# S5 output stage: PSUM bank split and matmul order in y_unit, with its evacuation copies

A Trainium2 kernel in Tile, reviewed for correctness before it was run.

## The reference

~~~python
import math
import jax, jax.numpy as jnp
from jax import lax
import numpy as np
D_MODEL = 1024
BATCH = 1
SEQ = 512
DEPTH = 1
SSM_WIDTH = D_MODEL
SSM_GROUP = 16
SSM_GROUPS = SSM_WIDTH // SSM_GROUP
SSM_STATE = 64
SSM_CHUNK = 128
DT_MIN = 1e-3
DT_MAX = 1e-1
HEAD_DIM = 64
HEADS_PER_GROUP = D_MODEL // 128
DILATED_GROUPS = ((128, 1), (512, 4), (2048, 16))
N_DIL = len(DILATED_GROUPS)
ATTN_WIDTH = HEADS_PER_GROUP * HEAD_DIM
QKV_WIDTH = N_DIL * ATTN_WIDTH
ROPE_DIM = HEAD_DIM // 4
ROPE_THETA = 500000.0
Q_BLOCK = 128
NEG_INF = -1e30
EPS = 1e-6
SPLITS = (SSM_WIDTH, SSM_WIDTH, QKV_WIDTH, QKV_WIDTH, QKV_WIDTH, ATTN_WIDTH, D_MODEL, D_MODEL)
IN_WIDTH = sum(SPLITS)
kernel_name = "hybrid_s5_dilated_attn_gated_block"
def rms_norm(x, w):
    xf = x.astype(jnp.float32)
    y = xf * lax.rsqrt(jnp.mean(xf * xf, axis=-1, keepdims=True) + EPS)
    return y * w.astype(jnp.float32)
def apply_partial_rope(x, positions):
    half = ROPE_DIM // 2
    inv_freq = ROPE_THETA ** (-jnp.arange(0, ROPE_DIM, 2, dtype=jnp.float32) / ROPE_DIM)
    ang = positions.astype(jnp.float32)[..., None] * inv_freq
    cos = jnp.cos(ang)[:, :, None, None, :]
    sin = jnp.sin(ang)[:, :, None, None, :]
    x1 = x[..., :half]
    x2 = x[..., half:ROPE_DIM]
    return jnp.concatenate([x1 * cos - x2 * sin, x2 * cos + x1 * sin, x[..., ROPE_DIM:]], axis=-1)
def _complex_diag_combine(e1, e2):
    a1r, a1i, b1r, b1i = e1
    a2r, a2i, b2r, b2i = e2
    ar = a2r * a1r - a2i * a1i
    ai = a2r * a1i + a2i * a1r
    br = a2r * b1r - a2i * b1i + b2r
    bi = a2r * b1i + a2i * b1r + b2i
    return (ar, ai, br, bi)
def s5_branch(u, lam_re, lam_im, log_dt, b_re, b_im, c_re, c_im, d_skip, w_glu):
    f32 = jnp.float32
    uf = u.astype(f32)
    lr, li = lam_re.astype(f32), lam_im.astype(f32)
    dt = jnp.exp(log_dt.astype(f32))[:, None]
    mag = jnp.exp(lr * dt)
    ab_re = mag * jnp.cos(li * dt)
    ab_im = mag * jnp.sin(li * dt)
    den = lr * lr + li * li
    nr = ab_re - 1.0
    f_re = (nr * lr + ab_im * li) / den
    f_im = (ab_im * lr - nr * li) / den
    br, bi = b_re.astype(f32), b_im.astype(f32)
    bb_re = f_re[..., None] * br - f_im[..., None] * bi
    bb_im = f_re[..., None] * bi + f_im[..., None] * br
    cr, ci = c_re.astype(f32), c_im.astype(f32)
    bsz, length, _ = u.shape
    n_chunks = length // SSM_CHUNK
    uc = uf.reshape(bsz, n_chunks, SSM_CHUNK, SSM_GROUPS, SSM_GROUP).transpose(1, 0, 2, 3, 4)
    def chunk_step(carry, u_c):
        h0_re, h0_im = carry
        bu_re = jnp.einsum('blgp,gnp->blgn', u_c, bb_re)
        bu_im = jnp.einsum('blgp,gnp->blgn', u_c, bb_im)
        a_re = jnp.broadcast_to(ab_re, bu_re.shape)
        a_im = jnp.broadcast_to(ab_im, bu_im.shape)
        pa_re, pa_im, hs_re, hs_im = lax.associative_scan(
            _complex_diag_combine, (a_re, a_im, bu_re, bu_im), axis=1)
        h_re = hs_re + pa_re * h0_re[:, None] - pa_im * h0_im[:, None]
        h_im = hs_im + pa_re * h0_im[:, None] + pa_im * h0_re[:, None]
        y = jnp.einsum('blgn,gpn->blgp', h_re, cr) - jnp.einsum('blgn,gpn->blgp', h_im, ci)
        return (h_re[:, -1], h_im[:, -1]), y
    zeros = jnp.zeros((bsz, SSM_GROUPS, SSM_STATE), f32)
    _, y = lax.scan(chunk_step, (zeros, zeros), uc)
    y = y.transpose(1, 0, 2, 3, 4).reshape(bsz, length, SSM_WIDTH)
    y = y + d_skip.astype(f32) * uf
    g = jax.nn.gelu(y)
    return g * jax.nn.sigmoid(g @ w_glu.astype(f32))
def dilated_attention(q, k, v):
    bsz, length = q.shape[0], q.shape[1]
    n_blocks = length // Q_BLOCK
    scale = 1.0 / math.sqrt(HEAD_DIM)
    k_groups = [k[:, :, g] for g in range(N_DIL)]
    v_groups = [v[:, :, g] for g in range(N_DIL)]
    def one_block(i):
        t = i * Q_BLOCK + jnp.arange(Q_BLOCK)
        q_blk = lax.dynamic_slice_in_dim(q, i * Q_BLOCK, Q_BLOCK, axis=1)
        outs, lses = [], []
        for g, (window, dil) in enumerate(DILATED_GROUPS):
            j = jnp.arange(window // dil + 1)
            idx = t[:, None] - dil * j[None, :]
            valid = idx >= 0
            idxc = jnp.maximum(idx, 0)
            kg = k_groups[g][:, idxc]
            vg = v_groups[g][:, idxc]
            s = jnp.einsum('bqhd,bqjhd->bqhj', q_blk[:, :, g], kg) * scale
            s = jnp.where(valid[None, :, None, :], s, NEG_INF)
            lse = jax.nn.logsumexp(s, axis=-1)
            p = jnp.exp(s - lse[..., None])
            outs.append(jnp.einsum('bqhj,bqjhd->bqhd', p, vg))
            lses.append(lse)
        w = jax.nn.softmax(jnp.stack(lses), axis=0)
        return jnp.einsum('gbqh,gbqhd->bqhd', w, jnp.stack(outs))
    o = lax.map(one_block, jnp.arange(n_blocks))
    return o.transpose(1, 0, 2, 3, 4).reshape(bsz, length, HEADS_PER_GROUP * HEAD_DIM)
def setup_inputs(seed: int = 0) -> dict:
    key = jax.random.key(seed)
    ks = jax.random.split(key, 20)
    f32 = jnp.float32
    x = jax.random.normal(ks[0], (BATCH, SEQ, D_MODEL), f32)
    start = jax.random.randint(ks[1], (BATCH, 1), 0, 1024, dtype=jnp.int32)
    positions = (start + jnp.arange(SEQ, dtype=jnp.int32)[None, :]).astype(jnp.int32)
    norm_w = 1.0 + 0.02 * jax.random.normal(ks[2], (DEPTH, D_MODEL), f32)
    w_in = jax.random.normal(ks[3], (DEPTH, D_MODEL, IN_WIDTH), f32) * D_MODEL ** -0.5
    n_idx = jnp.arange(SSM_STATE, dtype=f32)
    lam_re = -0.5 + 0.01 * jax.random.normal(ks[4], (DEPTH, SSM_GROUPS, SSM_STATE), f32)
    lam_im = math.pi * n_idx + 0.01 * jax.random.normal(ks[5], (DEPTH, SSM_GROUPS, SSM_STATE), f32)
    log_dt = jax.random.uniform(ks[6], (DEPTH, SSM_GROUPS), f32, math.log(DT_MIN), math.log(DT_MAX))
    b_scale = (2.0 * SSM_GROUP) ** -0.5
    b_re = jax.random.normal(ks[7], (DEPTH, SSM_GROUPS, SSM_STATE, SSM_GROUP), f32) * b_scale
    b_im = jax.random.normal(ks[8], (DEPTH, SSM_GROUPS, SSM_STATE, SSM_GROUP), f32) * b_scale
    c_scale = (2.0 * SSM_STATE) ** -0.5
    c_re = jax.random.normal(ks[9], (DEPTH, SSM_GROUPS, SSM_GROUP, SSM_STATE), f32) * c_scale
    c_im = jax.random.normal(ks[10], (DEPTH, SSM_GROUPS, SSM_GROUP, SSM_STATE), f32) * c_scale
    d_skip = jax.random.normal(ks[11], (DEPTH, SSM_WIDTH), f32)
    w_glu = jax.random.normal(ks[12], (DEPTH, SSM_WIDTH, SSM_WIDTH), f32) * SSM_WIDTH ** -0.5
    q_norm_w = 1.0 + 0.02 * jax.random.normal(ks[13], (DEPTH, N_DIL, HEAD_DIM), f32)
    k_norm_w = 1.0 + 0.02 * jax.random.normal(ks[14], (DEPTH, N_DIL, HEAD_DIM), f32)
    w_ssm_out = jax.random.normal(ks[15], (DEPTH, SSM_WIDTH, D_MODEL), f32) * SSM_WIDTH ** -0.5
    w_attn_out = jax.random.normal(ks[16], (DEPTH, ATTN_WIDTH, D_MODEL), f32) * ATTN_WIDTH ** -0.5
    w_o = jax.random.normal(ks[17], (DEPTH, D_MODEL, D_MODEL), f32) * D_MODEL ** -0.5
    return {"x": x, "positions": positions, "norm_w": norm_w, "w_in": w_in,
            "lam_re": lam_re, "lam_im": lam_im, "log_dt": log_dt,
            "b_re": b_re, "b_im": b_im, "c_re": c_re, "c_im": c_im,
            "d_skip": d_skip, "w_glu": w_glu, "q_norm_w": q_norm_w, "k_norm_w": k_norm_w,
            "w_ssm_out": w_ssm_out, "w_attn_out": w_attn_out, "w_o": w_o}
def reference(x, positions, norm_w, w_in, lam_re, lam_im, log_dt, b_re, b_im, c_re, c_im,
              d_skip, w_glu, q_norm_w, k_norm_w, w_ssm_out, w_attn_out, w_o):
    f32 = jnp.float32
    bsz, length, _ = x.shape
    offsets = np.cumsum(SPLITS)[:-1].tolist()
    for layer in range(DEPTH):
        h = rms_norm(x, norm_w[layer])
        proj = h @ w_in[layer].astype(f32)
        u_s, z_s, q, k, v, z_a, r_s, r_a = jnp.split(proj, offsets, axis=-1)
        y_s = s5_branch(u_s, lam_re[layer], lam_im[layer], log_dt[layer], b_re[layer], b_im[layer],
                        c_re[layer], c_im[layer], d_skip[layer], w_glu[layer])
        y_s = (y_s * jax.nn.silu(z_s)) @ w_ssm_out[layer].astype(f32)
        head_shape = (bsz, length, N_DIL, HEADS_PER_GROUP, HEAD_DIM)
        q = rms_norm(q.reshape(head_shape), q_norm_w[layer][None, None, :, None, :])
        k = rms_norm(k.reshape(head_shape), k_norm_w[layer][None, None, :, None, :])
        v = v.reshape(head_shape)
        q = apply_partial_rope(q, positions)
        k = apply_partial_rope(k, positions)
        y_a = dilated_attention(q, k, v)
        y_a = (y_a * jax.nn.silu(z_a)) @ w_attn_out[layer].astype(f32)
        m = jax.nn.sigmoid(r_s) * y_s + jax.nn.sigmoid(r_a) * y_a
        x = (x.astype(f32) + m @ w_o[layer].astype(f32)).astype(x.dtype)
    return x
_drawn_inputs = setup_inputs
def setup_inputs(seed=0):
    import zlib
    import numpy as np
    out = dict(_drawn_inputs(seed))
    spreads = {}
    factors = {'norm_w': 8.0,
     'lam_re': 64.0,
     'lam_im': 64.0,
     'log_dt': 64.0,
     'b_re': 64.0,
     'b_im': 64.0,
     'c_re': 64.0,
     'c_im': 64.0,
     'q_norm_w': 8.0,
     'k_norm_w': 8.0}
    for name, (base, spread) in spreads.items():
        noise = np.random.default_rng([zlib.crc32(name.encode()), seed]).standard_normal(out[name].shape)
        drawn = base * np.exp(spread * noise) if base else spread * noise
        out[name] = __import__('jax').numpy.asarray(drawn.astype(out[name].dtype))
    for name, factor in factors.items():
        out[name] = (out[name] * factor).astype(out[name].dtype)
    return out
~~~

## The kernel before

This version failed with a data race:

~~~text
PsumBankConflict: PSUM bank conflict (core 0): PE WRITE(yps_1953) and the earlier PE WRITE(yps_1953) both use PSUM bank 4, partitions 64-95, and nothing orders them: the earlier instruction is PE instruction #1074 and engine PE is only synchronized with PE instructions through #1043. PSUM collision: two Tensor Engine matmuls from different row tiles (stationary operands at SBUF partitions 0 and 64, tiling mode 64x64) write the same PSUM bank quadrant (partitions 64-127 and 64-127) without ordering. The PE array runs different row tiles of one tiling mode concurrently; on trn2 this is NRT error 1004 (PSUM_COLLISION) at 4 or more fp32 columns per matmul and silently wrong sums at 1-2 columns. Order the two with a semaphore wait, or put them on different banks. (neuron-cc's scheduler fences such pairs, in a pass concourse does not run; Tile serializes the accesses to each PSUM bank.)
Prior Instruction I-1958 :  PE Matmult wait:S[DVE_49]>=315 out=[dt.float32@yps_1953_set+32768:[[512, 64], [1, 64]]] in=[dt.float32@ab_523_set:[[4096, 64], [1, 64]], dt.float32@Xs_215_set:[[4096, 64], [1, 64]]] start_tensor_calc=False stop_tensor_calc=False tile_size=(64, 64) tile_position=(0, 64) 
Current Instruction I-1959 :  PE Matmult out=[dt.float32@yps_1953_set+32832:[[512, 64], [1, 64]]] in=[dt.float32@ab_523_set+262144:[[4096, 64], [1, 64]], dt.float32@Xs_215_set+262144:[[4096, 64], [1, 64]]] start_tensor_calc=False stop_tensor_calc=False tile_size=(64, 64) tile_position=(64, 64) 
~~~

Parts that the change does not touch are left out, as marked.

~~~python
import math
from contextlib import ExitStack
import numpy as np
import concourse.bass as bass
import concourse.tile as tile
from concourse import mybir
from concourse.masks import make_identity
from concourse._compat import with_exitstack
F32 = mybir.dt.float32
F32R = mybir.dt.float32r
I32 = mybir.dt.int32
AF = mybir.ActivationFunctionType
ALU = mybir.AluOpType
AX = mybir.AxisListType
PSUM = bass.MemoryType.PSUM
DRAM = bass.MemoryType.DRAM
P = 128
D = 1024
S = 512
KT = D // P
NB = S // P
G = 64
N = 64
Q = 16
T = 8
C = S // T
NJ = 8
NI = C // NJ
HD = 64
NP = 4
NG = 3
U0, ZS0, Q0, K0, V0, ZA0, RS0, RA0 = 0, 1024, 2048, 3584, 5120, 6656, 7168, 8192
EPS = 1e-6
BIG = 1e30
MAGIC = 12582912.0
# ... lines 36 to 38 left out
GELU_C = 0.7978845608028654
# ... lines 40 to 43 left out
PI_LO = float(np.nextafter(np.float32(math.pi), np.float32(0)))
INV_FREQ = [float(np.float32(np.float64(500000.0) ** np.float64(np.float32(-2.0 * i / 16.0)))) for i in range(8)]
@with_exitstack
def tile_hybrid_block(ctx: ExitStack, tc: tile.TileContext, x, positions, norm_w, w_in, lam_re, lam_im,
                      log_dt, b_re, b_im, c_re, c_im, d_skip, w_glu, q_norm_w, k_norm_w, w_ssm_out,
                      w_attn_out, w_o, out, dbg=None):
    nc = tc.nc
    pe, act, dve, pool, sp = nc.tensor, nc.scalar, nc.vector, nc.gpsimd, nc.sync
    dbg = dbg or {}
    cst = ctx.enter_context(tc.tile_pool(name="cst", bufs=1))
    wp = ctx.enter_context(tc.tile_pool(name="wp", bufs=3))
    big = ctx.enter_context(tc.tile_pool(name="big", bufs=1))
    tmp = ctx.enter_context(tc.tile_pool(name="tmp", bufs=6))
    sml = ctx.enter_context(tc.tile_pool(name="sml", bufs=2))
    dram = ctx.enter_context(tc.tile_pool(name="dram", bufs=1, space=DRAM))
    ps_first = ExitStack()
    ps_p = ps_first.enter_context(tc.tile_pool(name="ps_p", bufs=3, space=PSUM))
    ps_g = ps_first.enter_context(tc.tile_pool(name="ps_g", bufs=5, space=PSUM))
    scr_t = big.tile([P, 4096], F32, name="scr", tag="s4")
    scr_o = [0]
    def scr(shape, dtype=F32):
# ... lines 65 to 71 left out
        elif len(shape) == 4:
            v = v.rearrange("p (a b c) -> p a b c", b=shape[2], c=shape[3])
        return v if dtype == F32 else v.bitcast(dtype)
    def bank(name):
        return ps_g.tile([P, 512], F32, name=name, tag="g")
    def t2k(name, dtype=F32):
        return tmp.tile([P, 512], dtype, name=name, tag="t2k")
# ... lines 79 to 92 left out
    def mm3(o, lh, ll, rh, rl, first, last):
        pe.matmul(o, lh, rh, start=first, stop=False, skip_group_check=True)
        pe.matmul(o, lh, rl, start=False, stop=False, skip_group_check=True)
        pe.matmul(o, ll, rh, start=False, stop=last, skip_group_check=True)
    plan, loaded, look = [], [], 2
    n_ra = 2
    lo_w = [dve]
    def section(w, k0, k1, *cols):
        return [w[0][k0 * P:k1 * P, c:c + n] for c, n in cols]
    def cm_spec(w, c0, kts=KT):
        return (section(w, 0, kts, (c0, P)), kts, P)
    def tok_spec(w, *cols):
        return [(section(w, 4 * h, 4 * h + 4, *cols), 4, 256) for h in range(2)]
    def wide_spec(w, *cols):
        return [(section(w, 2 * h, 2 * h + 2, *cols), 2, 512) for h in range(4)]
    for c in range(KT):
        plan.append(cm_spec(w_in, U0 + c * P))
# ... lines 110 to 120 left out
    def head(base, g, hp):
        return (base + g * 512 + hp * P, P)
    for hp in range(NP):
        plan += wide_spec(w_in, head(Q0, 0, hp), head(K0, 0, hp), head(Q0, 1, hp), head(K0, 1, hp))
# ... lines 125 to 140 left out
    def get_w():
        i = taken[0]
        taken[0] += 1
        prefetch(i + 1 + look)
        return loaded[i]
    def load_w(srcs, kts, cols):
        raw = wp.tile([P, kts, cols], F32, name="w_raw", tag="w_raw", bufs=2)
# ... lines 148 to 150 left out
        hi = wp.tile([P, kts, cols], F32R, name="w_hi", tag="w_hi")
        lo = wp.tile([P, kts, cols], F32R, name="w_lo", tag="w_lo")
        split(hi, lo, raw, lo_eng=lo_w[0])
        return hi, lo
    def cm_unit(rh, rl, kts=KT):
        hi, lo = get_w()
        ps = ps_p.tile([P, 512], F32, name="pj", tag="pj")
        for k in range(kts):
            mm3(ps, hi[:, k], lo[:, k], rh[:, k], rl[:, k], k == 0, k == kts - 1)
        return ps
    ident = cst.tile([P, P], F32, name="ident")
    make_identity(nc, ident)
    nw8 = big.tile([KT, P], F32, name="nw8", tag="s7a")
    act.dma_start(nw8, norm_w[0].rearrange("(k p) -> k p", p=P))
    nwc = cst.tile([P, KT], F32, name="nwc")
    nps = bank("nps")
    pe.transpose(nps[:, 0:KT], nw8, ident[:KT, :KT])
    dve.tensor_copy(nwc, nps[:, 0:KT])
    x_all = big.tile([P, NB, D], F32, name="x_all", tag="s3")
# ... lines 170 to 177 left out
    hT_hi = cst.tile([P, KT, S], F32R, name="hT_hi")
    hT_lo = cst.tile([P, KT, S], F32R, name="hT_lo")
# ... lines 180 to 184 left out
    junk = big.tile([P, D], F32, name="junk", tag="s6a")
    for h in range(2):
# ... lines 187 to 196 left out
        for q in range(KT // 2):
            ps = bank("hps")
            pv = ps.rearrange("p (k r i) -> p k r i", k=2, r=2)
            for r in range(2):
                for k in range(2):
                    kk = 2 * q + k
                    pe.transpose(pv[:, k, r], x_t[2 * h + r][:, kk * P:(kk + 1) * P], ident)
            for k in range(2):
                kk, t = 2 * q + k, slice(256 * h, 256 * h + 256)
# ... lines 206 to 211 left out
    ud = dram.tile([8, Q, 8, T, C], F32, name="ud")
    Xs = big.tile([P, 2, G // 2, NI, NJ], F32, name="Xs", tag="s2")
    Xsv = Xs.rearrange("p a g i j -> p a g (i j)")
    def load_u(j, Uj=None):
        if Uj is None:
            Uj = t2k("Uj")
        sp.dma_start(Uj, ud[j].rearrange("q g s c -> s q g c"))
        return Uj.rearrange("p (g c) -> p g c", g=8)
    def coef(dst, p0, a1, a2, n0, n1, t, eng):
        n, ng = n1 - n0, dst.shape[1]
# ... lines 222 to 229 left out
    def u_unit(j, ps=None):
        if ps is None:
            ps = cm_unit(hT_hi, hT_lo)
        uT = t2k("uT")
        act.copy(uT.rearrange("p (h r i j) -> p r j i h", h=2, r=4, i=NI), ps.rearrange("p (r j i h) -> p r j i h", r=4, h=2, i=NI))
        sp.dma_start(ud[j].rearrange("q g s c -> g q (s c)"), uT)
    def w_unit(j):
# ... lines 237 to 240 left out
        W = big.tile([P, 8, P], F32, name="W", tag=("s6a", "s6b")[j % 2])
        for h in range(2):
            ps = bank("wps")
            for g in range(4):
                pe.transpose(ps[:, g * P:(g + 1) * P], ba[:, h, g].rearrange("p k q -> p (k q)"), ident)
            act.copy(W[:, 4 * h:4 * h + 4].rearrange("p g n -> p (g n)"), ps)
        return W
    def x_unit(j, W):
        Uj = load_u(j)
        ps = bank("xps")
        pv = ps.rearrange("p (a g c) -> p a g c", a=2, g=4)
        for g in range(4):
            for a in range(2):
                for h in range(2):
                    pe.matmul(pv[64 * h:64 * h + 64, a, g, :], W[:, 4 * a + g, 64 * h:64 * h + 64], Uj[:, 2 * g + h, :],
                              start=True, stop=True, skip_group_check=True)
        for a in range(2):
            act.copy(Xsv[:, a, 4 * j:4 * j + 4, NJ:C], pv[:, a, :, 0:C - NJ])
            act.copy(Xsv[:, a, 4 * j:4 * j + 4, 0:NJ], pv[:, a, :, C - NJ:C])
    first = [(get_w(), ps_p.tile([P, 512], F32, name="pj", tag="pj")) for _ in range(3)]
    for h in range(2):
# ... lines 262 to 315 left out
    pw = big.tile([G, 2, 9, N], F32, name="pw", tag="s7a")
# ... lines 317 to 335 left out
    tq = big.tile([G, 2, 4, N], F32, name="tq", tag="s7b")
# ... lines 337 to 345 left out
    H = G // 2
    AT = cst.tile([P, 2, H, 9], F32, name="AT")
    fT = cst.tile([P, 2, H], F32, name="fT")
    pool.memset(AT[:, 0, :, 8:9], 1.0)
    pool.memset(AT[:, 1, :, 8:9], 0.0)
    idg = ident[:G, :G].rearrange("p (m two) -> p two m", two=2)
    ps = bank("atp")
    for i in range(2):
        for k in range(8):
            for h in range(2):
                o = i * 8 * H + (7 - k) * H
                pe.matmul(ps[64 * h:64 * h + 64, o:o + H], pw[:, i, k], idg[:, h], start=True, stop=True,
                          skip_group_check=True)
        act.copy(AT[:, i, :, 0:8], ps[:, i * 8 * H:(i + 1) * 8 * H].rearrange("p (k g) -> p g k", k=8))
    ps = bank("ftp")
    for i in range(2):
        for h in range(2):
            pe.matmul(ps[64 * h:64 * h + 64, i * H:(i + 1) * H], pw[:, i, 8], idg[:, h], start=True, stop=True,
                      skip_group_check=True)
    act.copy(fT.rearrange("p a g -> p (a g)"), ps[:, 0:2 * H])
    A4 = cst.tile([P, 2, 2, H], F32, name="A4")
    for i in range(2):
# ... lines 368 to 370 left out
    dd = big.tile([P, 4096], F32, name="dd", tag="s1")
    D1 = dd[:, 0:1024].rearrange("p (a g q) -> p a g q", a=2, g=H)
    BB = dd[:, 2560:4096].rearrange("p (a g q) -> p a g q", a=3, g=H)
    bv = [b[0].rearrange("(m two) n q -> two n m q", two=2) for b in (b_re, b_im)]
    for h in range(2):
        for a in range(2):
            sp.dma_start(D1[64 * h:64 * h + 64, a], bv[a][h])
    nca = 8 * 9 * Q
    abt = big.tile([P, 4096], F32, name="ab", tag="s5")
# ... lines 380 to 397 left out
    sza = cst.tile([P, NP, S], F32, name="sza")
    gd = dram.tile([2, KT, P, S], F32, name="gd")
# ... lines 400 to 416 left out
    rad = dram.tile([KT, P, S], F32, name="rad")
# ... lines 418 to 432 left out
    colt = scr([P, P])
    pool.iota(colt, pattern=[[1, 4], [4, 32]], base=0, channel_multiplier=0, allow_small_or_imprecise_dtypes=True)
    rowt = scr([P, 1])
    jk = scr([P, P])
    dve.tensor_tensor_reduce(jk, colt, ident, 1.0, 0.0, ALU.mult, ALU.add, rowt)
    maskA = cst.tile([P, 2, P], F32, name="maskA")
    dve.tensor_scalar(maskA[:, 0], colt, rowt, BIG, op0=ALU.is_lt, op1=ALU.mult)
    dve.tensor_scalar(maskA[:, 1], colt, rowt, BIG, op0=ALU.is_gt, op1=ALU.mult)
    maskB = cst.tile([P, 2, P], F32, name="maskB")
# ... lines 442 to 458 left out
    wcol = cst.tile([P, NG, 2], F32, name="wcol")
    wps = bank("wcp")
    for g in range(NG):
        for a in range(2):
            wd = sml.tile([1, 2, HD], F32, name="wd", bufs=2)
            pool.tensor_copy(wd, qkw[0:1, a, g].unsqueeze(1).broadcast_to([1, 2, HD]))
            pe.matmul(wps[:, 2 * g + a:2 * g + a + 1], wd.rearrange("p a d -> p (a d)"), ident[0:1, 0:1],
                      start=True, stop=True, skip_group_check=True)
    dve.tensor_copy(wcol.rearrange("p g a -> p (g a)"), wps[:, 0:6])
    pool.memset(wcol[0:16], 1.0)
    pool.memset(wcol[64:80], 1.0)
    tC = cst.tile([P, NG, NB, 2, 16], F32, name="tC")
    tS = cst.tile([P, NG, NB, 2, 16], F32, name="tS")
# ... lines 472 to 476 left out
            pool.tensor_tensor(tC[:, g, :, a, 8:16], rcos, w2, op=ALU.mult)
            pool.tensor_tensor(tS[:, g, :, a, 0:8], rsin, w2, op=ALU.mult)
            pool.tensor_tensor(tS[:, g, :, a, 8:16], rsin, w1, op=ALU.mult)
    pool.tensor_scalar(tS[:, :, :, :, 0:8], tS[:, :, :, :, 0:8], -1.0, None, op0=ALU.mult)
    def tok_granule():
        pss = [ps_p.tile([P, 512], F32, name="pj", tag="pj") for _ in range(2)]
        for kh in range(2):
            hi, lo = get_w()
            for b in range(2):
                for rr in range(2):
                    r = 2 * b + rr
                    o = pss[b][:, rr * 256:(rr + 1) * 256]
                    for k in range(4):
                        kk = 4 * kh + k
                        mm3(o, hT_hi[:, kk, r * P:(r + 1) * P], hT_lo[:, kk, r * P:(r + 1) * P],
                            hi[:, k], lo[:, k], kh == 0 and k == 0 and rr == 0, kh == 1 and k == 3)
        return pss
    def v0_unit(hp, V):
        ps = cm_unit(hT_hi, hT_lo)
        vt = t2k("vt")
        act.copy(vt.rearrange("p (b r j) -> p r b j", r=4, b=4), ps.rearrange("p (r b j) -> p r b j", r=4, b=4))
        def finish():
            pt = bank("vtp")
            for b in range(NB):
                pe.transpose(pt[:, b * P:(b + 1) * P], vt[:, b * P:(b + 1) * P], ident)
            act.copy(V[:, 0].rearrange("p b c -> p (b c)"), pt)
        return finish
    def v_granule(hp, V):
        pss = tok_granule()
        for b in range(2):
            act.copy(V[:, 1:3, 2 * b:2 * b + 2], pss[b].rearrange("p (r g c) -> p g r c", r=2, g=2))
    def new_v():
        return big.tile([P, NG, NB, P], F32, name="V", tag="s6a")
    scn = big.tile([P, 4096], F32, name="scn", tag="s3")
    A4x = scn[:, 0:1024].rearrange("p (o a m) -> p o a m", o=2, a=2)
    tas = [scn[:, 1024 * i:1024 * i + 1024].rearrange("p (o a m) -> p o a m", o=2, a=2) for i in (1, 2)]
    E = scn[:, 3072:3584].rearrange("p (a m) -> p a m", a=2)
    pwx = scn[:, 3584:3840].rearrange("p (k a g) -> p k a g", k=4, a=2)
    A64 = scn[:, 3840:3968].rearrange("p (o a g) -> p o a g", o=2, a=2)
    n_ta = [0]
    H = G // 2
    def scan_tables():
        dve.tensor_copy(A4x.rearrange("p o a m -> p (o a) m").rearrange("p x (g j) -> p (x g) j", j=NJ),
                        A4.rearrange("p o a g -> p (o a g)").unsqueeze(2).broadcast_to([P, 4 * H, NJ]))
        for k in range(3):
            re, im = (A4[:, 0, 0], A4[:, 1, 0]) if k == 0 else (pwx[:, k - 1, 0], pwx[:, k - 1, 1])
            t = pwx[:, 3]
            dve.tensor_tensor(t[:, 0], re, re, op=ALU.mult)
            dve.tensor_tensor(t[:, 1], im, im, op=ALU.mult)
            dve.tensor_tensor(pwx[:, k, 0], t[:, 0], t[:, 1], op=ALU.subtract)
            dve.scalar_tensor_tensor(pwx[:, k, 1], re, 2.0, im, op0=ALU.mult, op1=ALU.mult)
        for i in range(2):
            dve.tensor_copy(A64[:, i, i], pwx[:, 2, 0])
        dve.tensor_copy(A64[:, 1, 0], pwx[:, 2, 1])
        dve.tensor_scalar(A64[:, 0, 1], pwx[:, 2, 1], -1.0, None, op0=ALU.mult)
    def step(dst, prev, x):
        ta = tas[n_ta[0] % 2]
        n_ta[0] += 1
        sh = [P, 2, 2 * H, NJ]
        dve.tensor_tensor(ta.rearrange("p o a (g j) -> p o (a g) j", j=NJ),
                          prev.rearrange("p a g j -> p (a g) j").unsqueeze(1).broadcast_to(sh),
                          A4x.rearrange("p o a (g j) -> p o (a g) j", j=NJ), op=ALU.mult)
        tv = ta.rearrange("p o a (g j) -> p o a g j", j=NJ)
        dve.tensor_tensor(dst, x, tv[:, :, 0], op=ALU.add)
        dve.tensor_tensor(dst, dst, tv[:, :, 1], op=ALU.add)
    Ev = E.rearrange("p a (g j) -> p a g j", j=NJ)
    def run_end(i):
        step(Ev, Xs[:, :, :, 1] if i == 1 else Ev, Xs[:, :, :, (i + 1) % NI])
    def run_carry(j):
        t = tas[0][:, :, :, 0:H]
        dve.tensor_tensor(t, Ev[:, :, :, j - 1].unsqueeze(1).broadcast_to([P, 2, 2, H]), A64, op=ALU.mult)
        cur = Ev[:, :, :, j]
        for i in range(2):
            dve.tensor_tensor(cur, cur, t[:, :, i], op=ALU.add)
    def run_first():
        S0 = Xs[:, :, :, 0]
        dve.tensor_copy(S0[:, :, :, 1:NJ], Ev[:, :, :, 0:NJ - 1])
        dve.memset(S0[:, :, :, 0:1], 0.0)
    scan_work = [scan_tables]
    scan_work += [lambda i=i: run_end(i) for i in range(1, NI)]
    scan_work += [lambda j=j: run_carry(j) for j in range(1, NJ)]
    scan_work += [run_first]
    scan_work += [lambda i=i: step(Xs[:, :, :, i], Xs[:, :, :, i - 1], Xs[:, :, :, i]) for i in range(1, NI)]
    V = None
    fill = list(order)
    def filler():
        nonlocal V
        kind, c = fill.pop(0)
        if kind == "v0":
            V = new_v()
            v0_unit(0, V)()
        elif kind == "v":
            v_granule(0, V)
        else:
            {"za": za_unit, "zs": zs_unit, "rs": rs_unit, "ra": ra_unit}[kind](c)
    for js in ((4,), (5, 6), (7, 8)):
        filler()
        wx(*js)
    gT_hi = big.tile([P, KT, S], F32R, name="gT_hi", tag="s3")
    gT_lo = big.tile([P, KT, S], F32R, name="gT_lo", tag="s4")
    Mb = [dd[:, o:o + 1024].rearrange("p (g k) -> p g k", g=8) for o in (0, 1024, 2048)]
    for M in Mb:
        pool.memset(M, 0.0)
    idp = ident.rearrange("p (m two q) -> p two m q", two=2, q=Q)
    def ca_unit(j):
        cn = sml.tile([P, P], F32, name="cn")
        rows = slice(j * P, (j + 1) * P)
        sp.dma_start(cn[:, 0:64], c_re[0].rearrange("g p n -> (g p) n")[rows])
        sp.dma_start(cn[:, 64:128], c_im[0].rearrange("g p n -> (g p) n")[rows])
        ps = bank("cps")
        for i in range(3):
            a = i % 2
            for h in range(2):
                pe.matmul(ps[64 * h:64 * h + 64, 64 * i:64 * i + 64], cn[:, 64 * a:64 * a + 64], idp[:, h],
                          start=True, stop=True, skip_group_check=True)
        p3 = sml.tile([P, 3, 4, Q], F32, name="p3")
        p3f = p3.rearrange("p a g q -> p (a g q)")
        act.copy(p3f[:, 0:64], ps[:, 0:64])
        act.activation(p3f[:, 64:192], ps[:, 64:192], AF.Copy, scale=-1.0)
        ca = ab[j % 3].rearrange("p (a g k q) -> p a g k q", a=2, g=4, k=9)
        for a in range(2):
            coef(ca[:, a], 4 * j, p3[:, a], p3[:, a + 1], 0, 9, abt[:, 3 * nca:], dve)
        dg = sml.tile([Q, 8, Q], F32, name="dg")
        sp.dma_start(dg.rearrange("q g p -> q (g p)"), d_skip[0:1, rows].to_broadcast([Q, P]))
        pool.tensor_tensor(dg, dg, ident[0:Q, 0:Q].unsqueeze(1).broadcast_to([Q, 8, Q]), op=ALU.mult)
        return ca, dg
    def m_unit(j, ca, dg):
        kt = big.tile([Q, 8, T, Q], F32, name="kt", tag=("s7a", "s7b")[j % 2])
        ps = bank("kps")
        for c in range(2):
            for gg in range(8):
                a, b, h, m = gg % 4, gg // 4, gg % 2, gg // 2
                sl = slice(64 * h, 64 * h + 64)
                pe.matmul(ps[32 * a:32 * a + Q, b * P:(b + 1) * P], BB[sl, 1 + c, 4 * j + m, :], ca[sl, c, m, 1:9, :],
                          start=c == 0, stop=c == 1, skip_group_check=True, tile_position=(64 * h, 32 * a))
        kv = kt.rearrange("q (b a) k p -> q a b (k p)", a=4)
        for a in range(4):
            act.copy(kv[:, a], ps[32 * a:32 * a + Q, 0:2 * P].rearrange("q (b m) -> q b m", b=2))
        pool.tensor_tensor(kt[:, :, T - 1, :], kt[:, :, T - 1, :], dg, op=ALU.add)
        M = Mb[j % 3]
        for t in range(T):
            pool.dma_start(M[Q * t:Q * t + Q, :, 0:P - Q * t], kt[:, :, t:].rearrange("q g k p -> q g (k p)"))
        return M
    def y_unit(j, ca, M, Uj):
        ysb = t2k("ysb").rearrange("c (t m) -> c t m", t=4)
        ps = bank("yps")
        for m in range(4):
            o = [[ps[64 - 64 * f:128 - 64 * f, (2 * m + h) * C:(2 * m + h + 1) * C] for f in range(2)] for h in range(2)]
            for h in range(2):
                for f in range(2):
                    pe.matmul(o[h][f], Uj[:, 2 * m + h, :], M[:, 2 * m + h, 64 * f:64 * f + 64], start=True, stop=False,
                              skip_group_check=True)
            for a in range(2):
                for f in range(2):
                    for h in range(2):
                        sl = slice(64 * h, 64 * h + 64)
                        pe.matmul(o[h][f], Xsv[sl, a, 4 * j + m], ca[sl, a, m, 4 * f:4 * f + 4, :], start=False,
                                  stop=a == 1, skip_group_check=True)
        act.copy(ysb.rearrange("c t (g q) -> c g t q", q=Q), ps.rearrange("c (g t q) -> c g t q", g=8, t=4))
        return ysb
    def g_unit(j, ysb):
        yT = bank("yT")
        for r in range(NB):
            pe.transpose(yT[:, r * P:(r + 1) * P], ysb[:, NB - 1 - r], ident)
        yv = yT.rearrange("p (r h i j) -> p r j i h", h=2, r=4, i=NI)
        s = t2k("gs")
        sv = s.rearrange("p (r j i h) -> p r j i h", r=4, h=2, i=NI)
        act.copy(sv, yv)
        q = t2k("gq")
        act.activation(q, s, AF.Square, scale=math.sqrt(0.044715))
        dve.scalar_tensor_tensor(q, q, 1.0, s, op0=ALU.add, op1=ALU.mult)
        act.activation(q, q, AF.Tanh, scale=GELU_C)
        dve.scalar_tensor_tensor(q, q, 1.0, s, op0=ALU.add, op1=ALU.mult)
        split(gT_hi[:, j], gT_lo[:, j], q, scale=0.5)
    cas, dgs, Ms, Us, ysbs = {}, {}, {}, {}, {}
    for j in range(3):
        cas[j], dgs[j] = ca_unit(j)
        if j < 2:
            Ms[j] = m_unit(j, cas[j], dgs[j])
    n_scan = 10
    for i in range(n_scan):
        filler()
        for f in scan_work[i * len(scan_work) // n_scan:(i + 1) * len(scan_work) // n_scan]:
            f()
    uss = big.tile([P, 2 * 512], F32, name="uss", tag="s6b")
    for j in range(2):
        Us[j] = load_u(j, uss[:, 512 * (j % 2):512 * (j % 2) + 512])
    for j in range(8):
        if j + 2 < 8:
            Ms[j + 2] = m_unit(j + 2, cas[j + 2], dgs[j + 2])
        filler()
        ysbs[j] = y_unit(j, cas.pop(j), Ms.pop(j), Us.pop(j))
        if j + 3 < 8:
            cas[j + 3], dgs[j + 3] = ca_unit(j + 3)
        if j + 2 < 8:
            Us[j + 2] = load_u(j + 2, uss[:, 512 * (j % 2):512 * (j % 2) + 512])
        if j > 0:
            g_unit(j - 1, ysbs.pop(j - 1))
    if fill:
        filler()
    g_unit(7, ysbs.pop(7))
    while fill:
        filler()
    if "gT" in dbg:
        sp.dma_start(dbg["gT"], gT_hi.bitcast(F32).rearrange("p k s -> p (k s)"))
    def wide_granule(th, tl, mid=None):
        pss = [ps_p.tile([P, 512], F32, name="pj", tag="pj") for _ in range(NB)]
        for kq in range(4):
            if mid:
                mid(kq)
            hi, lo = get_w()
            for r in range(NB):
                for k in range(2):
                    kk = 2 * kq + k
                    mm3(pss[r], th[:, kk, r * P:(r + 1) * P], tl[:, kk, r * P:(r + 1) * P], hi[:, k], lo[:, k],
                        kk == 0, kk == KT - 1)
        return pss
    def new_raw(i):
        return big.tile([P, NB, 256], F32, name="qraw", tag=("s7a", "s7b")[i])
    def qk_norm(gs, raws, sq):
        n = 4 * len(gs)
        v = sml.tile([P, 32], F32, name="qv", bufs=1)[:, 0:NB * n]
        rstd = sml.tile([P, 32], F32, name="qrstd", bufs=1)[:, 0:NB * n]
        qa = sml.tile([P, 32], F32, name="qa", bufs=1)[:, 0:NB * n]
        qb = sml.tile([P, 32], F32, name="qb", bufs=1)[:, 0:NB * n]
        dve.tensor_scalar(v.rearrange("p (r h) -> p r h", r=NB), sq, 1.0 / HD, EPS, op0=ALU.mult, op1=ALU.add)
        rsqrt(rstd, v, [P, NB * n], qa, qb)
        rs = rstd.rearrange("p (r h) -> p r h", r=NB)
        for i, (g, raw) in enumerate(zip(gs, raws)):
            rv = raw.rearrange("p r (h d) -> p r h d", h=4)
            dve.tensor_tensor(rv, rv, rs[:, :, 4 * i:4 * i + 4].unsqueeze(3).broadcast_to([P, NB, 4, HD]), op=ALU.mult)
            t1 = sml.tile([P, NB * 2, 2, 16], F32, name="rt1", bufs=1)
            t2 = sml.tile([P, NB * 2, 2, 16], F32, name="rt2", bufs=1)
            rh = raw.rearrange("p r (a h d) -> p (r a) h d", a=2, h=2)
            cv = tC[:, g].rearrange("p r a d -> p (r a) d").unsqueeze(2)
            sv = tS[:, g].rearrange("p r a d -> p (r a) d").unsqueeze(2)
            pool.tensor_tensor(t1, rh[:, :, :, 0:16], cv.broadcast_to([P, NB * 2, 2, 16]), op=ALU.mult)
            pool.tensor_tensor(t2[:, :, :, 0:8], rh[:, :, :, 8:16],
                               sv[:, :, :, 0:8].broadcast_to([P, NB * 2, 2, 8]), op=ALU.mult)
            pool.tensor_tensor(t2[:, :, :, 8:16], rh[:, :, :, 0:8],
                               sv[:, :, :, 8:16].broadcast_to([P, NB * 2, 2, 8]), op=ALU.mult)
            pool.tensor_tensor(rh[:, :, :, 0:16], t1, t2, op=ALU.add)
    def qk_turn(g, raw, QT, KA, KB):
        for a in range(2):
            ps = bank("qtp")
            pn = ps.rearrange("p (b r j) -> p r b j", r=4, b=4)
            for r in range(NB):
                o = pn[:, r] if g == 0 else ps[:, r * P:(r + 1) * P]
                pe.transpose(o, raw[:, r, a * P:(a + 1) * P], ident)
            if a == 0 or g == 0:
                parts = [(slice(0, P), QT[0][:, g], QT[1][:, g]) if a == 0 else (slice(0, P), KA[0], KA[1])]
            else:
                parts = [(slice(64 * h, 64 * h + 64), KB[0][64 * h:64 * h + 64, g - 1, h],
                          KB[1][64 * h:64 * h + 64, g - 1, h]) for h in range(2)]
            for sl, hi, lo in parts:
                w = wcol[sl, g, a:a + 1]
                act.activation(hi, ps[sl], AF.Copy, scale=w)
                dve.scalar_tensor_tensor(lo, ps[sl], w, hi.bitcast(F32), op0=ALU.mult, op1=ALU.subtract)
    def squares(sq, src):
        n = src.shape[1]
        s = t2k("qsq")
        act.activation(s[:, 0:n], src, AF.Square)
        sv = s[:, 0:n]
        sv = sv.rearrange("p (h d) -> p h d", d=HD) if len(sq.shape) == 2 else sv.rearrange("p (r h d) -> p r h d", r=2, d=HD)
        dve.tensor_reduce(sq, sv, AX.X, ALU.add)
    def qk_first(mid=None):
        pss = wide_granule(hT_hi, hT_lo, mid)
        raws = [new_raw(0), new_raw(1)]
        sq = sml.tile([P, NB, 8], F32, name="ssq")
        for r in range(NB):
            for i in range(2):
                act.copy(raws[i][:, r], pss[r][:, 256 * i:256 * i + 256])
            squares(sq[:, r], pss[r])
        qk_norm((0, 1), raws, sq)
        return raws
    def qk_second(hp, mid=None):
        pss = wide_granule(hT_hi, hT_lo, mid)
        raw = new_raw(0)
        V = new_v()
        sq = sml.tile([P, NB, 8], F32, name="ssq")[:, :, 0:4]
        for r in range(NB):
            act.copy(raw[:, r], pss[r][:, 0:256])
            squares(sq[:, r], pss[r][:, 0:256])
            act.copy(V[:, 1:3, r], pss[r][:, 256:512].rearrange("p (g c) -> p g c", g=2))
        qk_norm((2,), [raw], sq)
        return raw, V
    def qk_third(mid):
        pss = tok_granule()
        mid()
        raw = new_raw(0)
        sq = sml.tile([P, NB, 8], F32, name="ssq")[:, :, 0:4]
        for b in range(2):
            act.copy(raw[:, 2 * b:2 * b + 2].rearrange("p r c -> p (r c)"), pss[b])
            squares(sq[:, 2 * b:2 * b + 2], pss[b])
        qk_norm((2,), [raw], sq)
        return raw
    def scores(hp, QT, KA, KB):
        Pt = big.tile([P, 2, 2, NB, 256], F32, name="Pt", tag="s3")
        st = sml.tile([P, 2, 2, 2, NB], F32, name="st")
        def soft(h, kind, b, src):
            n0 = P if kind == 0 and b == 0 else 0
            o = Pt[:, h, kind, b, n0:256]
            nm = st[:, kind, 0, h, b:b + 1]
            dve.tensor_tensor_reduce(o, src[:, n0:256], (maskA_f, maskB_f)[kind][:, n0:256], 1.0, 3.0e38,
                                     ALU.add, ALU.min, nm)
            act.activation(o, o, AF.Exp, bias=nm, scale=-1.0, accum_out=st[:, kind, 1, h, b:b + 1])
        for b in range(NB):
            cb = slice(b * P, (b + 1) * P)
            ps = bank("sps")
            pv = ps.rearrange("p (h g k) -> p h g k", h=2, g=2)
            for g in range(2):
                mm3(pv[:, :, g], QT[0][:, 1 + g, cb], QT[1][:, 1 + g, cb], KB[0][:, g, :, cb], KB[1][:, g, :, cb],
                    True, True)
            for h in range(2):
                soft(h, 1, b, ps[:, h * 256:(h + 1) * 256])
        for bb in range(2):
            pss = [bank("sps") for _ in range(2)]
            for i in range(2):
                b = 2 * bb + i
# ... lines 796 to 798 left out
                for n, (x_, y_) in enumerate(((0, 0), (0, 1), (1, 0))):
                    for h in range(2):
                        po = slice(64 * h, 64 * h + 64)
                        pe.matmul(pss[h][:, cols], QT[x_][po, 0, cb], KA[y_][po, ks], start=n == 0, stop=n == 2,
                                  skip_group_check=True)
            for h in range(2):
                for i in range(2):
                    soft(h, 0, 2 * bb + i, pss[h][:, i * 256:(i + 1) * 256])
        sw = sml.tile([P, 2, 2, NB], F32, name="sw")
# ... lines 808 to 810 left out
        d = sml.tile([P, 2, 2, NB], F32, name="sd")
        nm = sml.tile([P, 2, NB], F32, name="snm")
        f = sml.tile([P, 2, 2, NB], F32, name="sf")
        lt = sml.tile([P, 2, NB], F32, name="slt")
# ... lines 815 to 823 left out
        fb = sml.tile([P, 2, NB], F32, name="sfb")
# ... lines 825 to 827 left out
        for h in range(2):
            for kind in range(2):
                for b in range(NB):
# ... lines 831 to 833 left out
                    dve.tensor_scalar(o, o, s, None, op0=ALU.mult)
        return Pt
    def values(hp, Pt, V):
        ot = ps_o.tile([P, 512], F32, name="ot", tag="o")
        ov = ot.rearrange("d (r b j) -> d b r j", r=4, b=4)
        pend = []
        def pv(kind, bb, pts):
            for i in range(2):
                b = 2 * bb + i
                for k in range(2):
                    if kind == 0 and b == 0 and k == 0:
                        continue
                    for h in range(2):
# ... lines 847 to 853 left out
                        first = kind == 0 and b == 0
                        pe.matmul(o, v, pts[h][:, (2 * i + k) * P:(2 * i + k + 1) * P], start=first,
                                  stop=kind == 1 and b == NB - 1 and k == 1, skip_group_check=True)
        n = 0
        for kind in range(2):
            for bb in range(2):
                pts = []
                k0 = 1 if kind == 0 and bb == 0 else 0
                for h in range(2):
                    ps = bank("ptp")
                    for i in range(2):
                        for k in range(2):
                            if 2 * i + k < k0:
                                continue
                            pe.transpose(ps[:, (2 * i + k) * P:(2 * i + k + 1) * P],
                                         Pt[:, h, kind, 2 * bb + i, k * P:(k + 1) * P], ident)
                    pt = PT[n % 4]
                    n += 1
                    if h == 0:
                        act.copy(pt[:, k0 * P:], ps[:, k0 * P:])
                    else:
                        dve.tensor_copy(pt[:, k0 * P:], ps[:, k0 * P:])
# ... lines 876 to 884 left out
    ps_p = ctx.enter_context(tc.tile_pool(name="ps_p2", bufs=4, space=PSUM))
    ps_g = ctx.enter_context(tc.tile_pool(name="ps_g2", bufs=3, space=PSUM))
    ps_o = ctx.enter_context(tc.tile_pool(name="ps_o", bufs=1, space=PSUM))
    yT_hi = big.tile([P, KT, S], F32R, name="yT_hi", tag="s1")
    yT_lo = big.tile([P, KT, S], F32R, name="yT_lo", tag="s2")
# ... lines 890 to 900 left out
    m1 = big.tile([P, KT, S], F32, name="m1", tag="s5")
# ... lines 902 to 908 left out
    qkp = [big.tile([P, 4096], F32R, name="qkp", tag=t) for t in ("s1", "s2")]
    QT = [t[:, 0:1536].rearrange("p (g s) -> p g s", g=NG) for t in qkp]
    KA = [t[:, 1536:2048] for t in qkp]
    KB = [t[:, 2048:4096].rearrange("p (g h s) -> p g h s", g=2, h=2) for t in qkp]
    zf = t2k("zf")
    pool.memset(zf, 0.0)
    for t in KB:
        for g in range(2):
            for h in range(2):
                z = slice(64 - 64 * h, 128 - 64 * h)
                act.copy(t[z, g, h], zf[z])
    QK = (QT, KA, KB)
    ptb = big.tile([P, 4, 512], F32, name="ptb", tag="s6b")
    PT = [ptb[:, i] for i in range(4)]
    aT = big.tile([P, 2, NP, S], F32R, name="aT", tag="s4")
# ... lines 924 to 930 left out
    for hp in range(NP):
        Pt = scores(hp, *QK)
        if hp < NP - 1:
# ... lines 934 to 940 left out
            V = V_next
# ... lines 942 to 952 left out
    mT_hi = big.tile([P, KT, S], F32R, name="mT_hi", tag="s1")
    mT_lo = big.tile([P, KT, S], F32R, name="mT_lo", tag="s2")
    for cc in range(KT // 2):
        hi, lo = get_w()
        for c2 in range(2):
# ... lines 958 to 960 left out
            ps = ps_p.tile([P, 512], F32, name="pj", tag="pj")
# ... lines 962 to 967 left out
    xr = big.tile([P, NB, D], F32, name="xr", tag="s3")
# ... lines 969 to 977 left out
_INS = ["x", "positions", "norm_w", "w_in", "lam_re", "lam_im", "log_dt", "b_re", "b_im", "c_re", "c_im",
        "d_skip", "w_glu", "q_norm_w", "k_norm_w", "w_ssm_out", "w_attn_out", "w_o"]
_OUTS = [((1, 512, 1024), "float32")]
def kernel(**inputs):
# ... lines 982 to 985 left out
    from concourse.bass_utils import run_bass_kernel_spmd as _run
    nc = _bacc.Bacc("TRN2", target_bir_lowering=False, num_devices=1)
    arrays, args = {}, []
    for name in _INS:
        a = _np.ascontiguousarray(inputs[name])
        arrays[f"in_{name}_dram"] = a
        args.append(nc.dram_tensor(f"in_{name}_dram", a.shape, _mybir.dt.from_np(a.dtype), kind="ExternalInput").ap())
    for i, (shape, dtype) in enumerate(_OUTS):
        dt = _mybir.dt.from_np(_np.dtype(dtype))
        args.append(nc.dram_tensor(f"out_{i}_dram", shape, dt, kind="ExternalOutput").ap())
    with _tile.TileContext(nc, schedule_with_timeline_sim=True) as tc:
        tile_hybrid_block(tc, *args)
    r = _run(nc, [arrays], core_ids=[0])
    got = tuple(r.results[0][f"out_{i}_dram"] for i in range(len(_OUTS)))
    return got[0]
~~~

## The change

The change removes the PSUM collision between the two 64-row tiles by giving each row half `h` its own bank, so concurrent row tiles never write the same bank quadrant. The full-height `Uj` by `M` matmuls for all four `m` are issued first and the 64x64 state matmuls follow, so the two row tiles can run side by side over a long stretch. Two ScalarE copies then interleave the even and odd groups back into `ysb`, leaving its layout for `g_unit` unchanged.

~~~diff
--- before.py
+++ after.py
@@ -618,22 +618,26 @@
             pool.dma_start(M[Q * t:Q * t + Q, :, 0:P - Q * t], kt[:, :, t:].rearrange("q g k p -> q g (k p)"))
         return M
     def y_unit(j, ca, M, Uj):
         ysb = t2k("ysb").rearrange("c (t m) -> c t m", t=4)
-        ps = bank("yps")
+        ps = [bank("yps") for _ in range(2)]
+        def o(m, h, f):
+            return ps[h][64 - 64 * f:128 - 64 * f, m * C:(m + 1) * C]
         for m in range(4):
-            o = [[ps[64 - 64 * f:128 - 64 * f, (2 * m + h) * C:(2 * m + h + 1) * C] for f in range(2)] for h in range(2)]
             for h in range(2):
                 for f in range(2):
-                    pe.matmul(o[h][f], Uj[:, 2 * m + h, :], M[:, 2 * m + h, 64 * f:64 * f + 64], start=True, stop=False,
+                    pe.matmul(o(m, h, f), Uj[:, 2 * m + h, :], M[:, 2 * m + h, 64 * f:64 * f + 64], start=True, stop=False,
                               skip_group_check=True)
+        for m in range(4):
             for a in range(2):
                 for f in range(2):
                     for h in range(2):
                         sl = slice(64 * h, 64 * h + 64)
-                        pe.matmul(o[h][f], Xsv[sl, a, 4 * j + m], ca[sl, a, m, 4 * f:4 * f + 4, :], start=False,
+                        pe.matmul(o(m, h, f), Xsv[sl, a, 4 * j + m], ca[sl, a, m, 4 * f:4 * f + 4, :], start=False,
                                   stop=a == 1, skip_group_check=True)
-        act.copy(ysb.rearrange("c t (g q) -> c g t q", q=Q), ps.rearrange("c (g t q) -> c g t q", g=8, t=4))
+        yv = ysb.rearrange("c t (m two q) -> c two m t q", two=2, q=Q)
+        for h in range(2):
+            act.copy(yv[:, h], ps[h][:, 0:256].rearrange("c (m t q) -> c m t q", m=4, t=4))
         return ysb
     def g_unit(j, ysb):
         yT = bank("yT")
         for r in range(NB):
~~~

## The check

The check is the build for the chip, then a run in the instruction-level simulator with its race detector on. The run must end, and the outputs must be finite and agree with the reference within bounds. The ways it can end:

A. it passes
B. a data race: two accesses to the same memory (SBUF, PSUM or DRAM) that nothing orders, a PSUM bank conflict among them
C. a semaphore race: a wait that different increments can meet, or an increment or clear that is not ordered with a wait and can change what the wait sees
D. deadlock or hang: instructions wait on each other for ever, whether the build finds the cycle, the simulator stops, or the run times out
E. NaN or inf turns up in an output or on the way
F. wrong values: finite, but they differ from the reference by more than the check allows
G. a read of memory that was never written or still holds another tile's data, or an access out of bounds
H. the build refuses the kernel: no space, an operand or instruction that the hardware rules do not allow, or a check of the builder such as low-precision accumulation
I. the chip stops the program with an error

## The review, before the run

**Row-tile collision (the reported failure).** Bank `ps[0]` now receives 64x64 matmuls only from SBUF partitions 0-63. Bank `ps[1]` receives them only from 64-127, through `sl = slice(64 * h, 64 * h + 64)`. The pair named in the message is therefore on different banks. The 128-row matmuls that precede them are another tiling mode, and the message confines the hazard to row tiles of one mode. A small doubt remains for `ps[1]`, where a 128-row write precedes a row-tile-64 write.

**Slots.** `ps_g` has 5 buffers and `ps_p` 3, which fills all 8 banks. `y_unit` now holds two of the five. `m_unit`, `ca_unit` and `g_unit` hold one each, and every tile is freed by its own copy. No cycle of waits appears.

**Evacuation.** Each bank holds columns `m*C` to `m*C+64`, so 256 columns are written on all 128 partitions and `ps[h][:, 0:256]` reads exactly those. The view `"c t (m two q) -> c two m t q"` puts group 2m+h at column 16(2m+h). This matches the old `(g q)` order, and both sides are [128, 4, 4, 16]. The copies depend on their own tile's matmuls, so PE and ScalarE are ordered.

**Operands.** `Uj[:, 2*m+h, :]` gives 64 output partitions and `M[..., 64*f:64*f+64]` gives 64 columns. `ca[sl, a, m, 4*f:4*f+4, :]` also gives 64 columns. The output partitions 64-64f are a legal column tile.

**Accumulation state: the least trusted place.** The Trainium skill's PSUM page says a start matmul clears the written-bits of the whole 2 KiB bank on the quadrants it writes. A later non-start matmul overwrites wherever the bit is clear. Take bank `ps[0]`, f=0, partitions 64-127:

- m=0, `start=True`: columns 0-63 are written and their bits set.
- m=1, `start=True`: every bit in those quadrants is cleared, then 64-127 are set.
- m=2 and m=3 repeat this. After the first loop only columns 192-255 have bits set.
- Second loop, m=0, a=0, `start=False`: the bits are clear, so the `Uj`·`M` result is replaced by `Xsv`·`ca`. Then a=1 adds.
- m=1 and m=2 go the same way. Only m=3 keeps its first term.

The f=1 half and bank `ps[1]` behave identically. Six of eight groups in every `j`, 48 of 64 in all, lose the `M` term. Program order on PE does not help, because this is the issued order. `skip_group_check=True` silences the builder's check of open groups.

`tok_granule` relies on the same bank-wide clear. It starts only with `kh == 0 and k == 0 and rr == 0` and lets `rr == 1` find clear bits. If the clear covered only the written columns, `tok_granule` would add onto old bank contents instead. The two functions cannot both be right.

**Does the loss show in the output?** The inputs scale `log_dt` by 64, giving about -442 to -147, so `exp(log_dt)` is 0 in fp32. Then `ab` is 1, `f` is 0, `bb` is 0 and the state is zero. The reference reduces to y = d_skip * u. In the kernel that product lives entirely in `M`, through `dg` in `m_unit`. The overwrite replaces it with the state term, about zero, so gelu gives about 0 for three quarters of the channels. With `norm_w` scaled by 8, u is about 8 in size, so the error in `y_s` is large. It is finite: nothing divides by it.

`m_unit` has the same open-group pattern: with `c` outermost, b=0 and b=1 both start in quadrant a. There the lost term is a product with `BB`, which is zero for these inputs, so it stays hidden.

**Sound repair.** Issue start only for m=0 of each (h, f), or finish each m's group before the next one starts.

Chances: A 6%, B 6%, C 1%, D 2%, E 2%, F 80%, G 1%, H 2%, I 0%.

Forecast: F.

## The result

The version gave wrong values.

~~~text
output 0 (1, 512, 1024): relative error 3.850e-01 (under 2e-2 is asked for); farthest at (0, 488, 402): -34.70505142211914 for -124.81749725341797
~~~

## The repair

A later version passed the same check. Against the failing version:

~~~diff
--- before.py
+++ after.py
@@ -597,21 +597,21 @@
         for a in range(2):
             coef(ca[:, a], 4 * j, p3[:, a], p3[:, a + 1], 0, 9, abt[:, 3 * nca:], dve)
         dg = sml.tile([Q, 8, Q], F32, name="dg")
         sp.dma_start(dg.rearrange("q g p -> q (g p)"), d_skip[0:1, rows].to_broadcast([Q, P]))
         pool.tensor_tensor(dg, dg, ident[0:Q, 0:Q].unsqueeze(1).broadcast_to([Q, 8, Q]), op=ALU.mult)
         return ca, dg
     def m_unit(j, ca, dg):
         kt = big.tile([Q, 8, T, Q], F32, name="kt", tag=("s7a", "s7b")[j % 2])
         ps = bank("kps")
-        for c in range(2):
-            for gg in range(8):
-                a, b, h, m = gg % 4, gg // 4, gg % 2, gg // 2
+        for gg in range(8):
+            a, b, h, m = gg % 4, gg // 4, gg % 2, gg // 2
+            for c in range(2):
                 sl = slice(64 * h, 64 * h + 64)
                 pe.matmul(ps[32 * a:32 * a + Q, b * P:(b + 1) * P], BB[sl, 1 + c, 4 * j + m, :], ca[sl, c, m, 1:9, :],
                           start=c == 0, stop=c == 1, skip_group_check=True, tile_position=(64 * h, 32 * a))
         kv = kt.rearrange("q (b a) k p -> q a b (k p)", a=4)
         for a in range(4):
             act.copy(kv[:, a], ps[32 * a:32 * a + Q, 0:2 * P].rearrange("q (b m) -> q b m", b=2))
         pool.tensor_tensor(kt[:, :, T - 1, :], kt[:, :, T - 1, :], dg, op=ALU.add)
         M = Mb[j % 3]
         for t in range(T):
@@ -619,19 +619,19 @@
         return M
     def y_unit(j, ca, M, Uj):
         ysb = t2k("ysb").rearrange("c (t m) -> c t m", t=4)
         ps = [bank("yps") for _ in range(2)]
         def o(m, h, f):
             return ps[h][64 - 64 * f:128 - 64 * f, m * C:(m + 1) * C]
         for m in range(4):
             for h in range(2):
                 for f in range(2):
-                    pe.matmul(o(m, h, f), Uj[:, 2 * m + h, :], M[:, 2 * m + h, 64 * f:64 * f + 64], start=True, stop=False,
+                    pe.matmul(o(m, h, f), Uj[:, 2 * m + h, :], M[:, 2 * m + h, 64 * f:64 * f + 64], start=m == 0, stop=False,
                               skip_group_check=True)
         for m in range(4):
             for a in range(2):
                 for f in range(2):
                     for h in range(2):
                         sl = slice(64 * h, 64 * h + 64)
                         pe.matmul(o(m, h, f), Xsv[sl, a, 4 * j + m], ca[sl, a, m, 4 * f:4 * f + 4, :], start=False,
                                   stop=a == 1, skip_group_check=True)
         yv = ysb.rearrange("c t (m two q) -> c two m t q", two=2, q=Q)
~~~

## Which parts matter

Each of these was run through the same check:

- only the part of the repair at lines 606 to 608 (from `for c in range(2):`) of the failing version: gave wrong values, as before
- only the part of the repair at lines 628 to 628 (from `pe.matmul(o(m, h, f), Uj[:, 2 * m + h, :], M[:, 2 * m + h, 64 * f:64 *`) of the failing version: passed the check

## Why

The fault is in the first loop of `y_unit`. It issues `pe.matmul(o(m, h, f), Uj[:, 2 * m + h, :], M[:, 2 * m + h, 64 * f:64 * f + 64], start=True, stop=False,` for every `m` before any state matmul runs. Four accumulation groups are then open together in the same quadrants of the same bank, and each one starts with a clear.

Take bank `ps[0]` with `f` = 0, which is partitions 64-127. The matmul for `m` = 0 writes columns 0-63 and sets their written-bits. The one for `m` = 1 also starts. As the Trainium skill's PSUM page states, a start clears the bits, not the data, over the whole 2 KiB bank on the quadrants written. The bits of columns 0-63 are now clear. The starts for `m` = 2 and `m` = 3 do the same to those before them, so only columns 192-255 end the first loop with bits set.

The second loop runs with `start=False`. For `m` = 0, 1 and 2 the `a` = 0 matmul finds clear bits and overwrites the `Uj`·`M` result. The `a` = 1 matmul then adds to that. Only `m` = 3 keeps all three terms. The other half of the partitions and bank `ps[1]` go the same way. By this count six of eight groups lose their `M` term in every `j`, or 48 of the 64 groups over all eight.

With these inputs the lost term is nearly everything. `log_dt` times 64 lies between about -442 and -147, so `dt` underflows to 0 in fp32. The reference's `f_re`, `f_im` and both `bb` terms become 0, and its y reduces to `d_skip` times u. In the kernel `d_skip` enters `M` through `pool.tensor_tensor(kt[:, :, T - 1, :], kt[:, :, T - 1, :], dg, op=ALU.add)`. Three quarters of the channels therefore reach the gelu near zero. They also spoil the GLU gate of the remaining quarter, because `g @ w_glu` mixes all channels. Everything stays finite, which fits a relative error of 3.850e-01.

The repair that counts is `start=m == 0` in that matmul. The first matmul on each (`h`, `f`) clears the bank's quadrants once. The matmuls for `m` = 1 to 3 use other columns, find clear bits there, overwrite and set them. Nothing clears them afterwards, so the state matmuls add. This line alone passed the check, and it cures the cause rather than hiding it.

The reordering in `m_unit` is not needed for this check: alone it still gave wrong values. By reading, it mends a flaw of the same kind. With `c` outermost, the start for `b` = 1 clears the bits of `b` = 0 in quadrant `a`, and the `c` = 1 matmul then overwrites the `c` = 0 product. That product contains `BB`, which should be zero here. An input with a non-zero `BB` was not run.

The version before the change appears to hold a smaller form of the fault. It started `h` = 0 and then `h` = 1 in one bank and the same quadrants before accumulating, so four of eight groups would lose their term. Its run stopped at the bank conflict, so its values were not seen. The bank split itself is kept in the passing version, and none of the later runs is reported to end in a collision.

The evidence does not derive the exact figure 3.850e-01 or the worst element. No run inspected `ysb` directly.

## On a chip

It would do the same harm on a chip: the skill's PSUM page reports, as measured on trn2, that a second start in one bank and quadrant makes the first group's next non-start matmul overwrite its partial sum, with no error raised. Only a comparison against a reference would show it.

## The review in hindsight

The review was right about the letter, the lines and the mechanism. The deciding step was the trip-by-trip count of written-bits, ending in "After the first loop only columns 192-255 have bits set." Checking that rule against `tok_granule`, which depends on the bank-wide clear, supported the reading from the code itself.

It then asked whether the lost term mattered for these inputs. It found that `d_skip` times u travels only through `M`, while the matching pattern in `m_unit` loses a product with `BB`. The runs of the two parts agree: the `m_unit` part alone does not help, and the `y_unit` part alone passes. Its first proposed repair, start only for `m` = 0, is the one that passed.

Two small flaws remain. It says that `skip_group_check=True` "silences the check of open groups", which nothing but the argument's name supports. It also treats the lost term only in the new code, although the old code, with both `h` starts in one bank before any accumulation, shows the same overwrite for half of the groups.

## What to carry to other kernels

When matmuls are regrouped so that several accumulation groups are open at once, list for each bank and 32-partition quadrant every start in issue order. Any start that falls between another group's first and last matmul discards that group's partial sum, even when the columns are disjoint. Where the groups use disjoint columns (disjoint partitions of one quadrant are not enough), let only the first matmul of each use of that bank and quadrant start; or else finish each group before the next one starts. A passing check does not clear such a pattern elsewhere, because a lost term that happens to be zero leaves no trace.
